# A change to a kernel

A Trainium2 kernel in Tile. Each change is traced through the code before it is run; then its result is given, and at the end why.

## The inputs

From the reference program:

~~~python
D_MODEL = 1024
BATCH = 1
SEQ = 512
DEPTH = 2
BLOCK_Q = 128
EPS = 1e-6
NEG_INF = -1e30
ROPE_THETA = 10000.0
MLA_HEADS = 8
MLA_Q_RANK = 256
MLA_KV_RANK = 128
MLA_NOPE = 64
MLA_ROPE = 32
MLA_QK = MLA_NOPE + MLA_ROPE
MLA_V = 64
SB_HEADS = 8
SB_DIM = 64
SB_WIDTH = SB_HEADS * SB_DIM
FOX_HEADS = 16
FOX_DIM = 64
FOX_WIDTH = FOX_HEADS * FOX_DIM
D_FF = ((8 * D_MODEL // 3 + 255) // 256) * 256
EVEN_IN = MLA_Q_RANK + MLA_KV_RANK + MLA_ROPE + 3 * SB_WIDTH
EVEN_OUT = MLA_HEADS * MLA_V + SB_WIDTH
ODD_IN = 3 * FOX_WIDTH + FOX_HEADS
ODD_OUT = FOX_WIDTH
DEPTH_2 = 1
N_MEM = 256
MLSTM_HEADS = 4
MLSTM_HEAD_DIM = D_MODEL // MLSTM_HEADS
MLSTM_DIM = MLSTM_HEADS * MLSTM_HEAD_DIM
MLSTM_CHUNK = 128
CONV_WIDTH = 4
SGU_GROUPS = 8
SGU_GROUP_DIM = D_MODEL // SGU_GROUPS
SGU_DIM = SGU_GROUPS * SGU_GROUP_DIM
SGU_CHUNK = 128
N_BRANCH = 2
IN_WIDTHS = (2 * MLSTM_DIM, MLSTM_DIM, MLSTM_DIM, MLSTM_HEADS, MLSTM_HEADS, SGU_DIM, SGU_DIM, N_BRANCH * D_MODEL)
def setup_inputs(seed=0):
    out = dict(first_inputs(seed))
    for name, value in second_inputs(seed + 1).items():
        if name != "x":
            out[name + "_2"] = value
    return out
def setup_inputs(seed=0):
    import zlib
    import numpy as np
    out = dict(_drawn_inputs(seed))
    spreads = {}
    factors = {'l0_mla_q_a_norm': 3.482,
     'l0_mla_q_norm': 2.677,
     'l0_mla_k_norm': 2.927,
     'norm_mix_g_2': 4.083,
     'b_gate_2': 8.0,
     'conv_b_2': 35.214,
     'mh_norm_g_2': 8.0,
     'sgu_norm_g_2': 5.923,
     'b_s_2': 5.2,
     'norm_x_g_2': 8.0,
     'norm_mem_g_2': 8.0,
     'norm_moe_g_2': 3.078,
     'b_rg_2': 29.988,
     'b_re_2': 19.912,
     'norm_f_g_2': 7.947}
    for name, (base, spread) in spreads.items():
        noise = np.random.default_rng([zlib.crc32(name.encode()), seed]).standard_normal(out[name].shape)
        drawn = base * np.exp(spread * noise) if base else spread * noise
        out[name] = __import__('jax').numpy.asarray(drawn.astype(out[name].dtype))
    for name, factor in factors.items():
        out[name] = (out[name] * factor).astype(out[name].dtype)
    return out
~~~

## The kernel

This version passes the check below. Parts that the changes do not touch are left out, as marked.

~~~python
from contextlib import ExitStack
import concourse.bass as bass
import concourse.tile as tile
from concourse import mybir
F32 = mybir.dt.float32
F32R = mybir.dt.float32r
BF = mybir.dt.bfloat16
I32 = mybir.dt.int32
U32 = mybir.dt.uint32
AF = mybir.ActivationFunctionType
ALU = mybir.AluOpType
AX = mybir.AxisListType
PSUM = bass.MemoryType.PSUM
D = 1024
# ... lines 15 to 28 left out
class K:
    def __init__(self, ctx, tc, a, o):
# ... lines 31 to 33 left out
        self.const = e(tc.tile_pool(name="const", bufs=1))
        self.rp = e(tc.tile_pool(name="rp", bufs=1))
        self.wstack = e(ExitStack())
        self.tmp = self.wstack.enter_context(tc.tile_pool(name="tmp", bufs=2))
        self.act = self.wstack.enter_context(tc.tile_pool(name="act", bufs=1))
        self.wp = self.wstack.enter_context(tc.tile_pool(name="wp", bufs=1))
        self.ps = e(tc.tile_pool(name="ps", bufs=4, space=PSUM))
        self.pt = e(tc.tile_pool(name="pt", bufs=2, space=PSUM))
        self.pa = e(tc.tile_pool(name="pa", bufs=2, space=PSUM))
# ... lines 43 to 47 left out
        nc.vector.tensor_scalar(self.ident[:], i[:], 0.0, None, op0=ALU.is_equal)
        self.identb = c.tile([128, 128], BF, name="identb")
        nc.vector.tensor_scalar(self.identb[:], i[:], 0.0, None, op0=ALU.is_equal)
        self.mask_q = c.tile([128, 128], BF, name="mask_q")
        nc.vector.tensor_scalar(self.mask_q[:], i[:], 0.0, -1e30, op0=ALU.is_gt, op1=ALU.mult)
        self.x = c.tile([128, 4, D], F32, name="x")
    def mark(self, name):
        pass
# ... lines 56 to 59 left out
    def mm(self):
        return self.ps.tile([128, 512], F32, name="mm", tag="mm")
    def tr(self):
        return self.pt.tile([128, 512], F32, name="tr", tag="tr")
    def wload(self, src, nk, C, raws=None):
        pieces = self.wpieces(src, nk, C, raws)
        p = next(pieces)
# ... lines 67 to 70 left out
    def wraw(self, src, k0, nk, C, eng=None):
        n = min(max(1, 2048 // C), nk - k0)
        raw = self.rp.tile([128, 2048], F32, name="raw", tag="raw", bufs=2)
        (eng or self.nc.sync).dma_start(raw[:, : n * C].rearrange("p (k c) -> p k c", c=C), src[:, k0:k0 + n, :])
        return raw
    def wpieces(self, src, nk, C, raws=None):
# ... lines 77 to 79 left out
        for k0 in range(0, nk, kb):
            n = min(kb, nk - k0)
            raw = raws.pop(0) if raws else self.wraw(src, k0, nk, C)
            for s0 in range(0, n, max(1, kb // 2)):
                m = min(max(1, kb // 2), n - s0)
                hi = self.wp.tile([128, 1024], F32R, name="whi", tag="whi", bufs=4)
                lo = self.wp.tile([128, 1024], F32R, name="wlo", tag="wlo", bufs=4)
                rr = raw[:, s0 * C:(s0 + m) * C]
                nc.scalar.copy(hi[:, : m * C], rr)
                nc.vector.tensor_tensor(out=lo[:, : m * C], in0=rr, in1=hi[:, : m * C].bitcast(F32), op=ALU.subtract)
                h3 = hi[:, : m * C].rearrange("p (k c) -> p k c", c=C)
                l3 = lo[:, : m * C].rearrange("p (k c) -> p k c", c=C)
# ... lines 92 to 101 left out
    def ws(self, *args, **kw):
        for _ in self.ws_steps(*args, **kw):
            pass
    def ws_steps(self, src, nk, C, hT, evac, N=512):
        nj = C // 128
        ps = [None] * nj
        for piece in self.wload(src, nk, C):
            for j in range(nj):
                if piece[0][0] == 0:
                    ps[j] = self.mm()
                for k, hi, lo in piece:
                    bh, bl = hT(k)
                    self.mm3(ps[j][:, :N], hi[:, j * 128:(j + 1) * 128], lo[:, j * 128:(j + 1) * 128], bh, bl, k == 0, k == nk - 1)
                if piece[-1][0] == nk - 1:
                    evac(j, ps[j])
                yield
    def narrow(self, src, hT, evac):
        nc = self.nc
        raw = self.rp.tile([128, 2048], F32, name="raw", tag="raw", bufs=2)[:, :256].rearrange("p (k c) -> p k c", c=32)
        both = self.wp.tile([128, 1024], F32R, name="whi", tag="whi", bufs=4)[:, :512].rearrange("p (k c) -> p k c", c=64)
        nc.sync.dma_start(raw, src)
        nc.scalar.copy(both[:, :, :32], raw)
        nc.vector.tensor_tensor(out=both[:, :, 32:], in0=raw, in1=both[:, :, :32].bitcast(F32), op=ALU.subtract)
        ps = self.mm()
        for k in range(8):
            for n in range(2):
                nc.tensor.matmul(ps[:64, :], both[:, k, :], hT(k)[n], start=k + n == 0, stop=k + n == 8)
        part = self.tmp.tile([128, D], F32, name="xn", tag="xn")[:64, :512]
        nc.scalar.copy(part, ps[:64, :])
        sel = self.tmp.tile([64, 36], F32, name="sel_n", tag="sel_n", bufs=1)
        nc.vector.tensor_reduce(out=sel[:, :32], in_=self.ident[:64, :64].rearrange("p (j f) -> p f j", f=32), op=ALU.add, axis=AX.X)
        nc.vector.tensor_copy(sel[:, 32:], sel[:, 4:8])
        ps = self.mm()
        nc.tensor.matmul(ps[:36, :], sel[:], part, start=True, stop=True)
        evac(0, ps)
    def ts(self, *args, **kw):
        for _ in self.ts_steps(*args, **kw):
            pass
    def ts_steps(self, src, nk, C, hT, evac, nt=4, first=False, last=False, whole=False, fine=False, bank=None, raws=None):
        ps = [None] * nt
        n = -(-nk // 2)
# ... lines 143 to 149 left out
        pieces = self.wload(src, nk, C, raws)
        for size in sizes:
            group = [kk for _ in range(size) for kk in next(pieces)]
            for t in range(nt):
                if group[0][0] == 0:
                    ps[t] = (bank or self.mm)()
                for k, hi, lo in group:
                    ah, al = hT(k)
                    sl = slice(t * 128, (t + 1) * 128)
                    self.mm3(ps[t][:, :C], ah[:, sl], al[:, sl], hi, lo, k == 0, k == nk - 1)
                    if (whole or fine) and k % 2 and k != group[-1][0]:
                        yield
                if group[-1][0] == nk - 1:
                    evac(t, ps[t])
                yield
    def rstd(self, out, ss, n, act=False):
        nc = self.nc
        w = ss.shape[-1]
        P = ss.shape[0]
        v = self.tmp.tile([128, 8], F32, name="rs_v", tag="rs_v")[:P, :w]
        r = self.tmp.tile([128, 8], F32, name="rs_r", tag="rs_r")[:P, :w]
        q = self.tmp.tile([128, 8], F32, name="rs_q", tag="rs_q")[:P, :w]
        tt = nc.vector.tensor_tensor
        nc.vector.tensor_scalar(v, ss, 1.0 / n, EPS, op0=ALU.mult, op1=ALU.add)
# ... lines 174 to 178 left out
        for i in range(1 if act else 3):
            if w == 1:
                nc.vector.scalar_tensor_tensor(q, r, v, r, op0=ALU.mult, op1=ALU.mult)
            else:
                tt(out=q, in0=r, in1=r, op=ALU.mult)
                tt(out=q, in0=q, in1=v, op=ALU.mult)
            nc.vector.tensor_scalar(q, q, -0.5, 1.5, op0=ALU.mult, op1=ALU.add)
            tt(out=out if act or i == 2 else r, in0=r, in1=q, op=ALU.mult)
    def bcast(self, src, n, name, pool=None, tag=None, eng=None, bufs=1):
        t = (pool or self.tmp).tile([128, n], F32, name=name, tag=tag or name, bufs=bufs)
        (eng or self.nc.gpsimd).dma_start(t[:], bass.AP(tensor=src.tensor, offset=src.offset, ap=[[0, 128], [1, n]]))
        return t
    def norm_tile(self, src, gb, n=D, act=True):
        nc = self.nc
        xn = self.tmp.tile([128, D], F32, name="xn", tag="xn")[:, :n]
        ss = self.tmp.tile([128, 1], F32, name="ss", tag="ss", bufs=4)
        nc.scalar.activation(xn, src, AF.Square, accum_out=ss[:])
        rs = self.tmp.tile([128, 1], F32, name="rs", tag="rs", bufs=4)
        self.rstd(rs[:], ss[:], n, act)
        nc.vector.scalar_tensor_tensor(xn, src, rs[:], gb, op0=ALU.mult, op1=ALU.mult)
        return xn
    def split_out(self, ps, hi, lo):
        self.nc.scalar.copy(hi, ps)
        self.nc.vector.tensor_tensor(out=lo, in0=ps, in1=hi.bitcast(F32), op=ALU.subtract)
    def to_T(self, src, nk, hi, lo, t):
        nc = self.nc
        for k0 in range(0, nk, 4):
            m = min(4, nk - k0)
            pt = self.tr()
            for k in range(m):
# ... lines 209 to 220 stand in the diff
        with self.tc.high_priority(offset=500):
            for t in range(4):
                xn[t] = self.norm_tile(self.x[:, t, :], gb[:])
                if not pinned:
                    self.to_T(xn[t], 8, hi, lo, t)
                elif t > 0:
                    self.to_T(xn[t - 1], 8, hi, lo, t - 1)
            if pinned:
                self.to_T(xn[3], 8, hi, lo, 3)
        self.nc = nc
        return lambda k: (hi[:, k], lo[:, k])
    def ffn(self, g, wgu, wdn):
        nc = self.nc
        gb = self.bcast(g, D, "gb")
        with self.tc.tile_pool(name="ff", bufs=1) as fp:
            def pair():
                return (fp.tile([128, 512], F32R, name="fhi", tag="fhi", bufs=13),
                        fp.tile([128, 512], F32R, name="flo", tag="flo", bufs=13))
            w0 = []
            for k0 in (0, 4):
                raw = self.rp.tile([128, 2048], F32, name="raw", tag="raw", bufs=2)
                nc.sync.dma_start(raw[:].rearrange("p (k c) -> p k c", c=512), wgu[0][:, k0:k0 + 4, :])
                for k in range(4):
# ... lines 244 to 250 stand in the diff
                    pg = {}
                    def evac(j, ps):
                        if j < 2:
                            sg = fp.tile([128, 512], F32, name="sg", tag="sg", bufs=3)
                            nc.scalar.activation(sg[:], ps[:], AF.Silu)
                            pg[j] = sg
                            return
                        sg = pg[j - 2]
                        hi, lo = pair()
                        nc.vector.tensor_tensor(out=sg[:], in0=sg[:], in1=ps[:], op=ALU.mult)
                        nc.scalar.copy(hi[:], sg[:])
                        nc.vector.tensor_tensor(out=lo[:], in0=sg[:], in1=hi[:].bitcast(F32), op=ALU.subtract)
                        hs.append((hi, lo))
                    if b == 0:
                        ps = [self.mm() for _ in range(4)]
                        for t in range(2):
                            sl = slice(t * 256, (t + 1) * 256)
                            for j in range(4):
                                js = slice(j * 128, (j + 1) * 128)
                                for k in range(8):
                                    bh, bl = hT(k)
                                    self.mm3(ps[j][:, sl], w0[k][0][:, js], w0[k][1][:, js], bh[:, sl], bl[:, sl], k == 0, k == 7)
                                if t == 1:
                                    evac(j, ps[j])
                    else:
                        self.ws(wgu[b], 8, 512, hT, evac)
                nk = 2 * (b1 - b0)
                for half in range(2):
                    def evac2(t, ps):
                        xs = self.x[:, t, half * 512:(half + 1) * 512]
                        nc.vector.tensor_tensor(out=xs, in0=xs, in1=ps[:], op=ALU.add)
                    self.ts(wdn[half][:, 2 * b0:2 * b1, :], nk, 512, lambda k: (hs[k][0][:], hs[k][1][:]), evac2, last=b0 > 0 and half == 1)
    def copy(self, i, out, src, scale=None):
        if i % 2:
            if scale is None:
                self.nc.vector.tensor_copy(out, src)
            else:
                self.nc.vector.tensor_scalar(out, src, scale, None, op0=ALU.mult)
        else:
            if scale is None:
                self.nc.scalar.copy(out, src)
            else:
                self.nc.scalar.mul(out, src, scale)
    def attn_steps(self, pool, pairs):
        nc = self.nc
        po = {}
        def logits(s):
# ... lines 298 to 301 left out
            for h in range(2):
# ... lines 303 to 309 left out
                nc.scalar.activation(p[:, :n], ps[:, :n], AF.Exp, bias=nm[:], accum_out=l[:])
# ... lines 311 to 314 left out
        def turn(s, ps):
            i = s % 4
            out = []
            for h, p in enumerate(ps):
# ... lines 319 to 323 left out
                self.copy(i + h, pT[:, :n], pt[:, :n])
                out.append(pT)
            return out
        def values(s, pTs):
            v, ohi, olo = pairs[s // 4][3:]
            i = s % 4
            if i == 0:
                po[s // 4] = self.mm()
# ... lines 332 to 347 left out
    def sb_head(self, pool, q, k, v, po):
        nc = self.nc
        sps = {}
        for kb in (3, 2, 1, 0):
            n = 512 - kb * 128
            z = self.mm()
# ... lines 354 to 373 left out
            else:
                xn = self.tmp.tile([128, 2, 512], F32R, name="xn", tag="xn")
                sph, spl = xn[:, 0], xn[:, 1]
                nc.vector.tensor_copy(sph[:, :n], sp[:, :n])
                nc.vector.tensor_tensor(out=spl[:, :n], in0=sp[:, :n], in1=sph[:, :n].bitcast(F32), op=ALU.subtract)
# ... lines 379 to 412 left out
    def rope(self, pool, x, t, H):
        nc = self.nc
        g = nc.gpsimd
        c = self.cos[:, t:t + 1, :].to_broadcast([128, H, 16])
        s = self.sin[:, t:t + 1, :].to_broadcast([128, H, 16])
        r1, r2 = x[:, :, 64:80], x[:, :, 80:96]
        m = [pool.tile([128, H, 16], F32, name=f"rp{i}", tag=f"rp{i}", bufs=2) for i in range(4)]
# ... lines 420 to 423 left out
        g.tensor_tensor(out=r1, in0=m[0][:], in1=m[1][:], op=ALU.subtract)
        g.tensor_tensor(out=r2, in0=m[2][:], in1=m[3][:], op=ALU.add)
    def heads_T(self, src, H, w, dst, t, scale=None):
        nc = self.nc
        for h0 in range(0, H, 4):
# ... lines 429 to 432 left out
            self.copy(t, dst[:w, h0:h0 + m, t * 128:(t + 1) * 128], pt[:w, : m * 128].rearrange("p (h c) -> p h c", c=128), scale)
# ... lines 434 to 436 left out
    def even_(self):
        nc, a, tc = self.nc, self.a, self.tc
        ex = tc.tile_pool
# ... lines 440 to 445 left out
        for t in range(4):
            sync.dma_start(self.x[:, t, :], x3[:, t, :])
            if t == 0:
                gb = self.bcast(a["l0_attn_norm"], D, "gb", eng=sync)
# ... lines 450 to 452 left out
        hT = self.norm_T(gb, True)
# ... lines 454 to 465 left out
        with ex(name="e_act", bufs=1) as ea:
# ... lines 467 to 472 left out
            with ex(name="e_pre", bufs=1) as ep:
# ... lines 474 to 484 left out
                self.mark("e.A")
                def ev_a(t, ps):
                    pj = ep.tile([128, 416], F32, name="pj", tag="pj", bufs=2)
                    nc.scalar.copy(pj[:], ps[:, :416])
# ... lines 489 to 491 left out
                    nc.scalar.activation(scr[:], pj[:, 384:], AF.Square, accum_out=krs[:, t:t + 1])
                    nc.vector.tensor_tensor(out=krr[:, t, 64:], in0=pj[:, 384:], in1=kg[:, 64:], op=ALU.mult)
                    self.rope(ep, krr[:, t:t + 1, :], t, 1)
                self.ts(a["w_a"], 8, 416, hT, ev_a, first=True, raws=raws)
                self.mark("e.MLAprep")
# ... lines 497 to 503 left out
                for g in range(2):
                    def ev_uq(t, ps):
                        x = ep.tile([128, 4, 96], F32, name="qtm", tag="qtm", bufs=4)
                        sc = ep.tile([128, 4, 96], F32, name="qsc", tag="qsc", bufs=2)
                        ss = ep.tile([128, 4], F32, name="ss4", tag="ss4", bufs=2)
# ... lines 509 to 518 left out
                    def ev_kv(t, ps):
                        x = ep.tile([128, 4, 96], F32, name="ktm", tag="qtm", bufs=4)
                        sc = ep.tile([128, 4, 96], F32, name="ksc", tag="qsc", bufs=2)
                        ss = ep.tile([128, 4], F32, name="ss4", tag="ss4", bufs=2)
# ... lines 523 to 552 left out
            with ex(name="e_at", bufs=1) as ep:
# ... lines 554 to 558 left out
                steps = self.attn_steps(ep, pairs)
                fill = rest
                for pr in range(4):
# ... lines 562 to 575 left out
                    for h in range(2):
                        hh = 2 * pr + h
# ... lines 578 to 586 left out
    def odd(self):
        nc, a, tc = self.nc, self.a, self.tc
        self.table("natural_log_exp_and_others")
        hT = self.norm_T(self.bcast(a["l1_attn_norm"], D, "gb"))
        with tc.tile_pool(name="o_act", bufs=1) as oa:
# ... lines 592 to 611 left out
            with tc.tile_pool(name="o_f", bufs=1) as of:
# ... lines 613 to 636 left out
            with tc.tile_pool(name="o_at", bufs=1) as ep:
                qk = {}
                def proj(b):
                    for n in "qk":
                        qk[n, b] = ep.tile([128, 4, 512], F32, name="f" + n, tag="f" + n, bufs=2)
                    def ev(t, ps):
                        x = tm[t % 2]
                        ss = ep.tile([128, 8], F32, name="ss8", tag="ss8", bufs=2)
# ... lines 645 to 649 left out
                        hs = slice(b * 4, b * 4 + 4)
# ... lines 651 to 683 left out
    def mixer(self):
        nc, a, tc = self.nc, self.a, self.tc
        g = nc.gpsimd
        tt = nc.vector.tensor_tensor
        stt = nc.vector.scalar_tensor_tensor
        self.table("natural_log_exp_and_others")
        hT = self.norm_T(self.bcast(a["m_norm_mix"], D, "gb"))
        with tc.tile_pool(name="m_act", bufs=1) as ma:
# ... lines 692 to 695 left out
            C = ma.tile([128, 4, 2, 257], F32, name="C", tag="C")
# ... lines 697 to 699 left out
            cb = ma.tile([128, 16], F32, name="cb")
# ... lines 701 to 711 left out
            with tc.tile_pool(name="m_if", bufs=1) as mi:
# ... lines 713 to 724 left out
                sel = mi.tile([4, 4], F32, name="sel")
# ... lines 726 to 773 left out
            with mw as mp:
                def conv(dst, blk):
                    def ev(j, ps):
                        T = blk * 4 + j
# ... lines 778 to 791 left out
                for c in range(4):
                    num = mp.tile([128, 4, 257], F32, name="num", tag="num", bufs=1)
                    ss = mp.tile([128, 4], F32, name="mss", tag="mss", bufs=2)
                    for h in range(4):
# ... lines 796 to 798 left out
                        E = mp.tile([128, 128], F32, name="E", tag="E", bufs=3)
# ... lines 800 to 829 left out
                    r = mp.tile([128, 4], F32, name="mr", tag="mr", bufs=2)
# ... lines 831 to 849 left out
                self.mark("m.sv")
                for blk in range(2):
# ... lines 852 to 854 left out
                    self.ts(a["m_w_sv"][blk], 8, 512, hT, ev_sv)
                self.mark("m.sgu")
                sgg = self.bcast(a["m_sgu_norm"], D, "gb")
                for t in range(4):
                    xs = vb[:, t, :]
                    sc = self.tmp.tile([128, D], F32, name="xn", tag="xn")
                    s1 = mp.tile([128, 1], F32, name="sgs", tag="sgs", bufs=2)
                    s2 = mp.tile([128, 1], F32, name="sgr", tag="sgr", bufs=2)
                    nc.scalar.activation(sc[:], xs, AF.Square, scale=0.5, accum_out=s1[:])
                    self.rstd(s2[:], s1[:], D)
                    nc.vector.tensor_scalar(s2[:], s2[:], 0.5, None, op0=ALU.mult)
                    stt(xs, xs, s2[:], sgg[:], op0=ALU.mult, op1=ALU.mult)
# ... lines 867 to 873 left out
                g.tensor_tensor(out=wsT[:], in0=wsT[:], in1=mk[:, None, :].to_broadcast([128, 8, 128]), op=ALU.mult)
# ... lines 875 to 879 left out
                self.mark("m.u")
                for blk in range(2):
# ... lines 882 to 887 left out
                    self.ts(a["m_w_u"][blk], 8, 512, hT, ev_u)
                def gate(w, dst, bias, after=None):
                    for blk in range(2):
                        if bias is not None:
                            gb = self.bcast(bias[blk * 512:(blk + 1) * 512], 512, *(("gb2", mp) if blk else ("gb",)))
                        def ev(t, ps):
# ... lines 894 to 896 left out
                            else:
                                tt(out=th[:], in0=ps[:], in1=gb[:], op=ALU.add)
                                nc.scalar.activation(th[:], th[:], AF.Tanh, scale=0.5)
                            d = dst(t)[:, blk * 512:(blk + 1) * 512]
                            stt(d, th[:], 1.0, d, op0=ALU.add, op1=ALU.mult)
                            if after:
                                after(blk, t)
                        self.ts(w[blk], 8, 512, hT, ev, last=after is not None)
                ya = lambda t: qT[:, t].rearrange("p a b -> p (a b)")
                self.mark("m.gates")
# ... lines 907 to 909 left out
                for blk, old in enumerate(("kT", "va")):
                    yT[blk] = ma.tile([128, 2, 4, 512], F32R, name=f"yT{blk}", tag=old)
# ... lines 912 to 916 left out
            self.cross_mem(ma.tile([128, 2, D], F32, name="mem", tag="C"))
            self.out_proj(a["m_w_out"], *[[yT[k // 4][:, i, k % 4] for k in range(8)] for i in range(2)])
    def cross_mem(self, mem):
# ... lines 920 to 922 left out
        xm = self.xstack.enter_context(self.tc.tile_pool(name="x_mem", bufs=1, side="right"))
# ... lines 924 to 926 left out
        gm = self.bcast(a["x_norm_mem"], D, "gb2", xm)
# ... lines 928 to 930 left out
    def cross(self, n1, n2, n3):
        nc, a, tc = self.nc, self.a, self.tc
        tt = nc.vector.tensor_tensor
        with tc.tile_pool(name="x_act", bufs=1) as xa:
            kT = xa.tile([128, 8, 256], F32, name="xkT")
            v = xa.tile([128, 2, D], F32, name="xv")
            qT = xa.tile([128, 8, 512], F32, name="xqT")
            mT = self.mT
            for b in range(2):
                self.ws(a["x_w_k"][b], 8, 512, mT, lambda j, ps: self.copy(j, kT[:, 4 * b + j, :], ps[:, :256]), N=256)
            for b in range(2):
                self.ts(a["x_w_v"][b], 8, 512, mT, lambda t, ps: self.copy(t, v[:, t, b * 512:(b + 1) * 512], ps[:]), nt=2)
            self.xstack.close()
            self.pieces, self.rings, self.next_piece = [], [], 0
            self.order = [(p, r) for p in range(16) for r in range(12)]
            self.total = n1 + n2 + n3
            self.n3 = n3 - 2
            self.ring(n1, "ring1", side="right")
            self.mark("x.q")
            hT = self.norm_T(self.bcast(a["x_norm_x"], D, "gb"))
            for b in range(2):
                self.ws(a["x_w_q"][b], 8, 512, hT, lambda j, ps: self.copy(j, qT[:, 4 * b + j, :], ps[:]))
            ohi, olo = self.new_T()
            self.mark("x.attn")
            def logits(s):
# ... lines 956 to 962 left out
                p = xa.tile([128, 256], F32, name="xp", tag="xp", bufs=5)
                l = xa.tile([128, 1], F32, name="xl", tag="xl", bufs=4)
                nc.scalar.activation(p[:], ps[:, :256], AF.Exp, bias=nm[:], scale=0.0625, accum_out=l[:])
# ... lines 966 to 968 left out
            def values(s, p):
                h, i = s // 4, s % 4
                if i == 0:
                    po[h] = [self.mm(), self.mm()]
# ... lines 973 to 975 left out
                pT = xa.tile([128, 256], F32, name="xpT", tag="xp", bufs=5)
                self.copy(i, pT[:], pt[:, :256])
# ... lines 978 to 989 left out
        self.ring(n2, "ring2", side="right")
        self.x_out = a["x_w_o"], [ohi[:, k] for k in range(8)], [olo[:, k] for k in range(8)]
    def piece(self):
# ... lines 993 to 1001 left out
        t = pool.tile([128, 2048], F32, name="raw", tag=tag, bufs=n)[:].rearrange("p (a b) -> p a b", a=2)
# ... lines 1003 to 1020 left out
    def ring(self, n, name, pool=None, **kw):
        self.rings.append((n, pool or self.ctx.enter_context(self.tc.tile_pool(name=name, bufs=1, **kw)), name if pool else "ring"))
        for i in range(n):
            self.piece()
    def moe(self, out):
        nc, a, tc = self.nc, self.a, self.tc
        g = nc.gpsimd
        tt = nc.vector.tensor_tensor
        stt = nc.vector.scalar_tensor_tensor
# ... lines 1030 to 1032 left out
        T, E = 64, 32
        ma = e(tc.tile_pool(name="moe_a", bufs=1, side="right"))
        code = ma.tile([128, 4, E], F32, name="code")
# ... lines 1036 to 1043 left out
        io = ma.tile([128, 128], F32, name="io")
# ... lines 1045 to 1051 left out
        g.iota(io[:], pattern=[[1, 128]], base=1, channel_multiplier=0, allow_small_or_imprecise_dtypes=True)
        nc.gpsimd.dma_start(gc[:], a["e_norm_c"])
        pe = Pinned(nc.tensor, tc)
        def gather(sel, early=()):
            xe = []
            def rows(ps, k0, ts_, flat=False):
                for k in range(2):
                    ks = slice((k0 + k) * 128, (k0 + k + 1) * 128)
                    for t in ts_:
                        for i in range(2):
                            pe.matmul(ps[:, k * 256:(k + 1) * 256], hs[t][i][:, ks], sel(t), start=t + i == 0 and not (flat and k), stop=t + i == 4, skip_group_check=flat)
            first = [self.at() for _ in early[:2]]
            for ts_ in early:
                for k0, ps in zip((0, 2), first):
                    rows(ps, k0, ts_, True)
                yield xe
            for k0 in range(0, 8, 2):
                if first:
                    ps = first.pop(0)
                    rows(ps, k0, (3,), True)
                else:
                    ps = self.at()
                    rows(ps, k0, range(4))
                xe.append(xp.tile([128, 2, 256], F32, name="xe", tag="xe", bufs=4))
                for k in range(2):
                    o, col = ps[:, k * 256:(k + 1) * 256], gc[:, k0 + k:k0 + k + 1]
                    if k0 % 4:
                        ts(xe[-1][:, k, :], o, col, None, op0=ALU.mult)
                    else:
                        nc.scalar.mul(xe[-1][:, k, :], o, col)
                yield xe
        with tc.tile_pool(name="moe_r", bufs=1, side="right") as mr:
            def T_(shape, name, dt=F32):
                return mr.tile(shape, dt, name=name)
            bias = self.bcast(a["e_b"], 36, "e_bias", mr)
            wr = T_([128, 8, 36], "wr")
            nc.gpsimd.dma_start(wr[:], a["e_w_r"])
            pair, part = T_([128, 36], "pair"), T_([128, 128], "part")
            tt(out=pair[:], in0=self.ident[:, :36], in1=self.ident[:, T:T + 36], op=ALU.add)
            g.memset(part[:], 0.0)
            L = T_([128, 4, 36], "L")
            rs = T_([128, 4], "rs")
            sb = T_([128, 128], "strict_b", BF)
            ob = T_([128, 128], "ones_b", BF)
            nc.vector.tensor_scalar(sb[:], self.jp[:], 0.0, None, op0=ALU.is_gt)
            g.memset(ob[:], 1.0)
            desc = T_([128, E], "desc")
            ts(desc[:], io[:, :E], -1.0, E + 1.0, op0=ALU.mult, op1=ALU.add)
            tt(out=wr[:], in0=wr[:], in1=gc[:, :, None].to_broadcast([128, 8, 36]), op=ALU.mult)
            self.tmp = mr
            sel = ma.tile([128, 4, 2, 128], F32R, name="sel", tag="sel", bufs=1)
            def route(t):
                xt = self.x[:, t, :]
                ss = mr.tile([128, 1], F32, name="ss", tag="ss", bufs=4)
                hT = mr.tile([128, 8, 128], F32, name="rhT", tag="rhT", bufs=2)
                for k0 in (0, 4):
                    pt = self.tr()
                    for k in range(4):
                        nc.tensor.transpose(pt[:, k * 128:(k + 1) * 128], xt[:, (k0 + k) * 128:(k0 + k + 1) * 128], self.ident[:])
                    self.copy(k0 // 4 if t < 2 else 0, hT[:, k0:k0 + 4, :], pt[:].rearrange("p (k c) -> p k c", c=128))
                nc.scalar.activation(sel[:].rearrange("p t a s -> p (t a s)"), xt, AF.Square, accum_out=ss[:])
                self.rstd(rs[:, t:t + 1], ss[:], D, True)
                yield
                ps = self.at()
                for k in range(8):
                    nc.tensor.matmul(ps[k % 2 * T:k % 2 * T + 36, :128], wr[:, k, :], hT[:, k, :], start=k < 2, stop=k > 5)
                for i, p in enumerate((slice(0, 36), slice(T, T + 36))):
                    self.copy(i, part[p, :], ps[p, :128])
                yield
                nc.tensor.matmul(ps[:, 128:164], part[:], pair[:], start=True, stop=True)
                stt(L[:, t, :], ps[:, 128:164], rs[:, t:t + 1], bias[:], op0=ALU.mult, op1=ALU.add)
            self.mark("out_proj")
            for _ in self.out_steps(*self.x_out, 0, 0, 8):
                pass
            ways = [route(t) for t in range(4)]
# ... lines 1127 to 1151 stand in the diff
                red(out=m[:, r], in_=v, op=ALU.max, axis=AX.X)
                for t in range(r.start, r.stop):
                    stt(q[:, t], v[:, t - r.start], m[:, t:t + 1], desc[:, :n], op0=ALU.is_equal, op1=ALU.mult)
                red(out=j[:, r], in_=q[:, r], op=ALU.max, axis=AX.X)
                tt(out=q[:, r], in0=desc[:, None, :n].to_broadcast([128, r.stop - r.start, n]), in1=bc(j[:, r], n), op=ALU.is_equal)
            gm, v1, v2, jx = (T_([128, 4], n) for n in ("gm", "v1", "v2", "jx"))
            og, pen = (T_([128, 4, 4], n) for n in ("og", "pen"))
            em, o1, o2, cnt = (T_([128, 4, E], n) for n in ("em", "o1", "o2", "cnt"))
            cb = T_([128, 4, E], "cnt_b", BF)
            def choose(r):
                first_max(L[:, r, 0:4], 4, r, gm, og, jx)
                ts(pen[:, r], og[:, r], 2e30, -1e30, op0=ALU.mult, op1=ALU.add)
                for t in range(r.start, r.stop):
                    tt(out=em[:, t].rearrange("p (g j) -> p g j", j=8), in0=L[:, t, 4:36].rearrange("p (g j) -> p g j", j=8), in1=pen[:, t, :, None].to_broadcast([128, 4, 8]), op=ALU.min)
                first_max(em[:, r], E, r, v1, o1, jx)
                stt(em[:, r], o1[:, r], -2e30, em[:, r], op0=ALU.mult, op1=ALU.add)
# ... lines 1168 to 1184 stand in the diff
            nc.scalar.activation(ex[:], ex[:], AF.Exp)
            red(out=pg[:], in_=ex[:], op=ALU.add, axis=AX.X)
            nc.vector.reciprocal(pg[:], pg[:])
            tt(out=e2[:], in0=v2[:], in1=v1[:], op=ALU.subtract)
            nc.scalar.activation(e2[:], e2[:], AF.Exp)
            ts(dn[:], e2[:], 1.0, None, op0=ALU.add)
            nc.vector.reciprocal(dn[:], dn[:])
            tt(out=dn[:], in0=dn[:], in1=pg[:], op=ALU.mult)
            tt(out=e2[:], in0=e2[:], in1=dn[:], op=ALU.mult)
            tt(out=dn[:], in0=dn[:], in1=rs[:], op=ALU.mult)
            tt(out=e2[:], in0=e2[:], in1=rs[:], op=ALU.mult)
            tt(out=o1[:], in0=o1[:], in1=bc(dn, E), op=ALU.mult)
            tt(out=o2[:], in0=o2[:], in1=bc(e2, E), op=ALU.mult)
            tt(out=gate[:, :, :, 0:2], in0=o1[:].rearrange("p t (a b) -> p t a b", b=2), in1=o2[:].rearrange("p t (a b) -> p t a b", b=2), op=ALU.add)
            nc.vector.tensor_copy(gate[:, :, :, 2], bc(rs, E // 2))
            pc = self.at()
            for u in range(4):
                nc.tensor.matmul(pc[:, :E], ob[:], cb[:, u, :], start=u == 0, stop=u == 3)
            nc.vector.tensor_copy(tot[:], pc[:, :E])
        self.table("silu_and_others")
        mp = e(tc.tile_pool(name="moe_w", bufs=1, side="right", reuse_waits="tile"))
        self.mp, self.xp = mp, xp
        def hidden(pg, pu, gs, r, n=1):
            sg = mp.tile([128, 512], F32, name="sg", tag="sgm", bufs=1)
            nc.scalar.activation(sg[:], pg[:], AF.Silu, scale=r)
            for c in range(n):
                sl = slice(c * 512 // n, (c + 1) * 512 // n)
                stt(sg[:, sl], sg[:, sl], gs, pu[:, sl], op0=ALU.mult, op1=ALU.mult)
            return sg
        def turn(sg, n=1):
            hT = mp.tile([128, 4, 128], F32, name="hT", tag="hT", bufs=1)
            flat = hT[:].rearrange("p f s -> p (f s)")
            for c in range(n):
                pt = self.mm()
                sl = slice(c * 512 // n, (c + 1) * 512 // n)
                for f in range(sl.start, sl.stop, 128):
                    pe.transpose(pt[:, f:f + 128], sg[:, f:f + 128], self.ident[:])
                nc.scalar.copy(flat[:, sl], pt[:, sl])
            return hT
        def scatter(sel, cols, n):
            pt = self.tr()
            for t in range(4):
                pe.transpose(pt[:, t * 128:(t + 1) * 128], sel(t).bitcast(F32), self.ident[:])
            sT = mp.tile([128, 512], F32R, name="sT", tag="sT", bufs=2)
            nc.scalar.copy(sT[:], pt[:])
            pc = self.tr()
            for t in range(4):
                pe.matmul(pc[:, :n], sel(t).bitcast(F32), cols(t), start=t == 0, stop=t == 3)
# ... lines 1233 to 1235 left out
        def split_y(i, py):
            y = [mp.tile([128, 512], F32R, name=f"y{n}{i}", tag=f"y{n}" if i == 0 else t, bufs=1) for n, t in (("h", "hT"), ("l", "sgm"))]
            self.split_out(py[:], y[0][:], y[1][:])
            return slice(i * 512, (i + 1) * 512), y[0][:], y[1][:]
        def quarters(y):
            sl, yh, yl = y
            return [(slice(sl.start + c, sl.start + c + 256), yh[:, c:c + 256], yl[:, c:c + 256]) for c in (0, 256)]
# ... lines 1243 to 1253 left out
        def block_rows(j):
# ... lines 1255 to 1259 left out
            o3 = oh[:, None, :E].to_broadcast([128, 4, E])
            tt(out=pr_[:], in0=code[:], in1=o3, op=ALU.mult)
            red(out=cj[:], in_=pr_[:], op=ALU.add, axis=AX.X)
            ts(cj[:], cj[:], oh[:, E:E + 1], None, op0=ALU.subtract)
# ... lines 1264 to 1267 left out
            sel = ma.tile([128, 4, 128], F32R, name="sel_j", tag="sel", bufs=1)
            tt(out=sel[:], in0=cj[:, :, None].to_broadcast([128, 4, 128]), in1=io[:, None, :].to_broadcast([128, 4, 128]), op=ALU.is_equal)
            xe = []
            for i in range(2):
                xs = mp.tile([128, 512], F32, name="xs_j", tag=("yh", "yl")[i], bufs=1)
                ps = self.at()
                sl = slice(i * 512, (i + 1) * 512)
                for t in range(4):
                    pe.matmul(ps[:], sel[:, t, :], hs[t][0][:, sl], start=t == 0, stop=False)
                    pe.matmul(ps[:], sel[:, t, :], hs[t][1][:, sl], start=False, stop=t == 3)
                self.copy(i, xs[:], ps[:])
# ... lines 1279 to 1281 left out
                k4 = slice(4 * i, 4 * i + 4)
                xe.append(xp.tile([128, 4, 128], F32, name="xe_j", tag="xe", bufs=4))
                tt(out=xe[i][:], in0=pt[:].rearrange("p (k s) -> p k s", s=128), in1=gc[:, k4, None].to_broadcast([128, 4, 128]), op=ALU.mult)
            return (xe,) + scatter(lambda t: sel[:, t, :], lambda t: gj[:, t, :], 2)
        def block(rows, weights):
            xe, sT, gs = rows
            pg, pu = self.mm(), self.mm()
            for k in range(0, 8, 2):
                w = weights(k // 2)
                for kk in range(2):
                    for o, c in ((pg, 0), (pu, 512)):
                        pe.matmul(o[:], xe[k // 4][:, k % 4 + kk, :], w[:, kk, c:c + 512], start=k + kk == 0, stop=k + kk == 7)
            sg = hidden(pg, pu, gs[:, 0:1], gs[:, 1:2])
            hT = turn(sg)
            ys = []
            for i in range(2):
                py = self.mm()
                w = weights(4 + i)[:].rearrange("p a (b c) -> p (a b) c", c=512)
                for f in range(4):
                    pe.matmul(py[:], hT[:, f, :], w[:, f], start=f == 0, stop=f == 3)
                ys.append(split_y(i, py))
            return sT, ys
        def split():
# ... lines 1305 to 1310 left out
            stt(few[:, 0], to2[:, :, 1], 64.0, few[:, 0], op0=ALU.is_gt, op1=ALU.mult)
# ... lines 1312 to 1315 left out
            ts(few[:, 1], rowi[:].to_broadcast([128, h]), 32.0, 1 / 32, op0=ALU.is_lt, op1=ALU.mult)
            tt(out=second[:], in0=few[:, 0], in1=few[:, 1], op=ALU.mult)
            stt(second[:], rowi[:].to_broadcast([128, h]), 64.0, second[:], op0=ALU.is_ge, op1=ALU.add)
            tt(out=w[:], in0=code[:], in1=cap[:, None, :].to_broadcast([128, 4, E]), op=ALU.is_le)
            tt(out=slot[:], in0=code[:], in1=w[:], op=ALU.mult)
            s1, s2 = (slot[:].rearrange("p t (a b) -> p t a b", b=2)[:, :, :, i] for i in range(2))
            w2 = w[:, :, :h]
            stt(w2, s1, 1.0, few[:, 0:1].to_broadcast([128, 4, h]), op0=ALU.is_ge, op1=ALU.mult)
# ... lines 1324 to 1328 left out
        def further():
            q = xp.tile([128, 16, E], F32, name="ov_q", tag="xe", bufs=4)[:]
            tmp = mp.tile([128, 5, E], F32, name="ov", tag="pr_j", bufs=1)[:]
            nb, cum, one, ej, bj, cj = tmp[:, 0], tmp[:, 1], tmp[:, 2], tmp[:, 3, :16], tmp[:, 3, 16:], tmp[:, 4, :16]
            g.memset(one, 1.0)
            tt(out=cum, in0=tot[:], in1=cap[:], op=ALU.subtract)
            ts(nb, cum, 0.0, None, op0=ALU.is_gt)
            for i in (1, 2, 3):
                stt(nb, cum, 128.0 * i, nb, op0=ALU.is_gt, op1=ALU.add)
            nc.vector.tensor_tensor_scan(cum, one, nb, 0.0, op0=ALU.mult, op1=ALU.add)
            j16 = io[:, :16, None].to_broadcast([128, 16, E])
            tt(out=q, in0=cum[:, None, :].to_broadcast([128, 16, E]), in1=j16, op=ALU.is_lt)
            red(out=ej, in_=q, op=ALU.add, axis=AX.X)
            ts(ej, ej, float(E - 1), 1.0, op0=ALU.min, op1=ALU.add)
            tt(out=ohb[:, :, :E], in0=io[:, None, :E].to_broadcast([128, 16, E]), in1=ej[:, :, None].to_broadcast([128, 16, E]), op=ALU.is_equal)
            tt(out=nb, in0=cum, in1=nb, op=ALU.subtract)
            tt(out=q, in0=ohb[:, :, :E], in1=nb[:, None, :].to_broadcast([128, 16, E]), op=ALU.mult)
            red(out=bj, in_=q, op=ALU.add, axis=AX.X)
            tt(out=q, in0=ohb[:, :, :E], in1=cap[:, None, :].to_broadcast([128, 16, E]), op=ALU.mult)
            red(out=cj, in_=q, op=ALU.add, axis=AX.X)
            tt(out=bj, in0=io[:, :16], in1=bj, op=ALU.subtract)
            stt(cj, bj, 128.0, cj, op0=ALU.mult, op1=ALU.add)
# ... lines 1351 to 1358 left out
        def quad(Q):
            sel = ma.tile([128, 4, 2, 128], F32R, name="sel", tag="sel", bufs=1)
            for t in range(4):
                for p in range(2):
                    c0 = 4 * Q + 2 * p
                    ts(sel[:, t, p], io[:], slot[:, t, c0:c0 + 1], None, op0=ALU.is_equal)
                    stt(sel[:, t, p], io[:], slot[:, t, c0 + 1:c0 + 2], sel[:, t, p].bitcast(F32), op0=ALU.is_equal, op1=ALU.add)
            return sel, gather(lambda t: sel[:, t].rearrange("p a s -> p (a s)"))
        def pair(P, sel):
            sT, gs = scatter(lambda t: sel[:, t, P % 2], lambda t: gate[:, t, P, :], 3)
            if P < 2:
                nc.vector.tensor_copy(gs[T:, 0:1], gs[T:, 1:2])
            else:
                ts(gs[:, 1:2], gs[:, 1:2], gs[:, 0:1], second[:, P:P + 1], op0=ALU.subtract, op1=ALU.mult)
                tt(out=gs[:, 0:1], in0=gs[:, 0:1], in1=gs[:, 1:2], op=ALU.add)
            return sT, gs
        def parts(P):
            if P < 2:
                return [(0, T, slice(0, 1)), (T, T, slice(1, 2))]
            x = nc.values_load(regs[0:1, 33 + P:34 + P], engines=[mybir.EngineType.PE], min_val=0, max_val=1)
            return [(0, 32, bass.ds(x, 1)), (32, 32, slice(0, 1)), (64, 64, slice(1, 2))]
        last = iter(())
        def over():
            ws = [self.place() for _ in range(2)]
            n_over = nc.values_load(regs[0:1, 0:1], min_val=0, max_val=15)
            with tc.For_i(0, n_over, 1) as j:
# ... lines 1385 to 1389 left out
                for _ in self.finish(combine(sT, quarters(ys[0]) + quarters(ys[1])), 0):
                    pass
        for P in range(16):
            Q, pr = P // 2, P % 2
            if P == 15:
                norm = self.final(out, pe, fc, ones)
                next(norm)
            self.mark(f"moe{Q}.{pr}")
            runs = parts(P)
            pg, pu = self.mm(), self.mm()
            for k in range(8):
                if k % 2 == 0:
                    next(last, None)
                    next(last, None)
                w = take()
                for o, c in ((pg, 0), (pu, 512)):
                    for s0, n, h in runs:
                        pe.matmul(o[s0:s0 + n, :], xe[k // 2][:, k % 2, 128 * pr + s0:128 * pr + s0 + n], w[:, h, c:c + 512], start=k == 0, stop=k == 7)
                self.piece()
                if not pr and k in (0, 2, 4):
                    next(steps, None)
                if P == 15 and k in (1, 2):
                    next(norm)
                if P == 0 and k == 6:
                    cols = pair(0, sel)
            sT, gs = cols
            sg = hidden(pg, pu, gs[:, 0:1], gs[:, 2:3], 1 + P // 15)
            if pr and Q < 7:
                xe = next(steps)
            if not pr:
                cols = pair(P + 1, sel)
            hT = turn(sg, 1 + P // 15)
            if P == 15:
                self.table("natural_log_exp_and_others")
            if pr and Q < 7:
                next(steps)
                cols = pair(P + 1, sel)
            if P == 0:
                split()
            if not pr and Q < 7:
                sel, steps = quad(Q + 1)
# ... lines 1431 to 1448 left out
                    y = [xp.tile([128, 256], F32R, name=f"y{n}x", tag="xe", bufs=4)[:] for n in "hl"]
# ... lines 1450 to 1460 left out
    def place(self):
        n, pool, tag = self.rings[0]
        return pool.tile([128, 2, D], F32, name="ring", tag=tag, bufs=n)
    def final(self, out, pe, gain, ones):
        nc, mp = self.nc, self.mp
        self.o_ss = mp.tile([128, 4, 4], F32, name="fss")
        self.tmp = mp
# ... lines 1468 to 1471 left out
        gb = self.place()
# ... lines 1473 to 1481 left out
    def finish(self, steps, i):
        nc, ss = self.nc, self.o_ss
        tt = nc.vector.tensor_tensor
# ... lines 1485 to 1513 left out
    def out_proj(self, w, hi, lo, done=(0, 0)):
# ... lines 1515 to 1613 left out
~~~

## The check

Each version is built for the chip and then run in the instruction-level simulator with its race detector on. The run must end, and the outputs must be finite and agree with the reference within bounds. A version can fail by a data race, a semaphore race, a deadlock, NaN or inf, wrong values, a read of memory that it has not written, or a refusal by the build. The simulator fills memory that was never written with NaN and refuses most reads of bytes that still belong to an earlier tile. Tile gives a tile its slot at its first write; tiles of one tag take their slots in the order in which the code first writes them, while other ready work may be reordered; a deadlock over slots is found when the kernel is built.

## Change 1, to the kernel above

~~~diff
--- before.py
+++ after.py
@@ -209,12 +209,12 @@
                 nc.tensor.transpose(pt[:, k * 128:(k + 1) * 128], src[:, (k0 + k) * 128:(k0 + k + 1) * 128], self.ident[:])
             p3 = pt[:, : m * 128].rearrange("p (k c) -> p k c", c=128)
             self.split_out(p3, hi[:, k0:k0 + m, t * 128:(t + 1) * 128], lo[:, k0:k0 + m, t * 128:(t + 1) * 128])
-    def new_T(self, nk=8, N=512):
-        hi = self.act.tile([128, nk, N], F32R, name="hThi", tag="hThi")
-        lo = self.act.tile([128, nk, N], F32R, name="hTlo", tag="hTlo")
+    def new_T(self, pool=None):
+        hi = (pool or self.act).tile([128, 8, 512], F32R, name="hThi", tag="hThi")
+        lo = (pool or self.act).tile([128, 8, 512], F32R, name="hTlo", tag="hTlo")
         return hi, lo
-    def norm_T(self, gb, pinned=False):
-        hi, lo = self.new_T()
+    def norm_T(self, gb, pinned=False, pool=None):
+        hi, lo = self.new_T(pool)
         nc, xn = self.nc, {}
         if pinned:
             self.nc = Engines(nc, scalar=Pinned(self.nc.scalar, self.tc))
@@ -244,7 +244,7 @@
                     hi, lo = pair()
                     self.split_out(raw[:, k * 512:(k + 1) * 512], hi[:], lo[:])
                     w0.append((hi, lo))
-            hT = self.norm_T(gb)
+            hT = self.norm_T(gb, pool=fp)
             for (b0, b1) in ((0, 6), (6, 11)):
                 hs = []
                 for b in range(b0, b1):
@@ -1127,25 +1127,6 @@
             for i, _ in enumerate(self.out_steps(*self.x_out, 1, 0, 8, last=True, fine=True)):
                 if 6 < i < 13:
                     next(ways[(i - 7) // 3], None)
-            self.mark("router")
-            for t in range(4):
-                if t < 3:
-                    next(ways[t + 1], None)
-                for _ in ways[t]:
-                    pass
-            for way in ways:
-                for _ in way:
-                    pass
-            self.ring(2, "raw", self.rp)
-            self.wstack.close()
-            hx = e(tc.tile_pool(name="moe_h", bufs=1, reuse_waits="tile"))
-            xp = e(tc.tile_pool(name="moe_x", bufs=1, reuse_waits="tile"))
-            hs = [[hx.tile([128, D], F32R, name=f"h{n}{t}") for n in "hl"] for t in range(4)]
-            for t in range(4):
-                xt, (hh, hl) = self.x[:, t, :], hs[t]
-                self.copy(t < 2, hh[:], xt)
-                (nc.vector if t == 1 else g).tensor_tensor(out=hl[:], in0=xt, in1=hh[:].bitcast(F32), op=ALU.subtract)
-            self.ring(self.n3, "ring3")
             def bc(t, n):
                 return t[:, :, None].to_broadcast([128, t.shape[1], n])
             def first_max(v, n, r, m, q, j):
@@ -1168,17 +1149,39 @@
                 first_max(em[:, r], E, r, v2, o2, jx)
                 tt(out=cb[:, r], in0=o1[:, r], in1=o2[:, r], op=ALU.add)
                 tt(out=cnt[:, r], in0=o1[:, r], in1=o2[:, r], op=ALU.add)
+            def place(r):
+                choose(r)
+                pr = self.mm()
+                for t in range(r.start, r.stop):
+                    for u in range(t + 1):
+                        pe.matmul(pr[:, t * E:(t + 1) * E], (sb if u == t else ob)[:], cb[:, u, :], start=u == 0, stop=u == t)
+                stt(code[:, r], pr[:, r.start * E:r.stop * E].rearrange("p (t e) -> p t e", e=E), 1.0, cnt[:, r], op0=ALU.add, op1=ALU.mult)
+                for t in range(r.start, r.stop):
+                    tt(out=sel[:, t].rearrange("p a (b s) -> p (a b) s", s=T), in0=code[:, t, :4][:, :, None].to_broadcast([128, 4, T]), in1=io[:, None, :T].to_broadcast([128, 4, T]), op=ALU.is_equal)
+            self.mark("router")
+            for t in range(4):
+                if t < 3:
+                    next(ways[t + 1], None)
+                for _ in ways[t]:
+                    pass
+                if t == 1:
+                    with tc.high_priority(offset=200):
+                        place(slice(0, 2))
+            self.ring(2, "raw", self.rp)
+            self.wstack.close()
+            hx = e(tc.tile_pool(name="moe_h", bufs=1, reuse_waits="tile"))
+            xp = e(tc.tile_pool(name="moe_x", bufs=1, reuse_waits="tile"))
+            hs = [[hx.tile([128, D], F32R, name=f"h{n}{t}") for n in "hl"] for t in range(4)]
+            for t in range(4):
+                xt, (hh, hl) = self.x[:, t, :], hs[t]
+                self.copy(t < 2, hh[:], xt)
+                (nc.vector if t == 1 else g).tensor_tensor(out=hl[:], in0=xt, in1=hh[:].bitcast(F32), op=ALU.subtract)
+            self.ring(self.n3, "ring3")
             with tc.high_priority(offset=200):
                 steps = gather(lambda t: sel[:, t].rearrange("p a s -> p (a s)"), ((0, 1), (2,)))
-                for r in (slice(0, 2), slice(2, 3), slice(3, 4)):
-                    choose(r)
-                    pr = self.mm()
-                    for t in range(r.start, r.stop):
-                        for u in range(t + 1):
-                            pe.matmul(pr[:, t * E:(t + 1) * E], (sb if u == t else ob)[:], cb[:, u, :], start=u == 0, stop=u == t)
-                    stt(code[:, r], pr[:, r.start * E:r.stop * E].rearrange("p (t e) -> p t e", e=E), 1.0, cnt[:, r], op0=ALU.add, op1=ALU.mult)
-                    for t in range(r.start, r.stop):
-                        tt(out=sel[:, t].rearrange("p a (b s) -> p (a b) s", s=T), in0=code[:, t, :4][:, :, None].to_broadcast([128, 4, T]), in1=io[:, None, :T].to_broadcast([128, 4, T]), op=ALU.is_equal)
+                xe = next(steps)
+                for r in (slice(2, 3), slice(3, 4)):
+                    place(r)
                     xe = next(steps)
             ex, pg, e2, dn = pen, gm, jx, v1
             tt(out=ex[:], in0=L[:, :, 0:4], in1=bc(gm, 4), op=ALU.subtract)
~~~

### Trace

1. The diff, in order.
 - `new_T` loses `nk, N` and takes `pool`. The tiles stay [128, 8, 512] F32R, tags `hThi`/`hTlo`.
 - `norm_T` gains `pool` and passes it on.
 - `ffn` calls `norm_T(gb, pool=fp)`, so 2 × 16 KiB per partition move into the `ff` pool.
 - In `moe`, the router drain, `self.ring(2, "raw", ...)`, `wstack.close()`, `hx`, `xp`, `hs` and ring3 move below the definitions of `bc`, `first_max` and `choose`.
 - A function `place(r)` holds the former loop body: `choose`, PSUM tile `pr` (tag `mm`), `code[:, r]`, `sel[:, t]`.
 - `place(slice(0, 2))` is now called inside the drain loop at `t == 1`. The later section calls `next(steps)`, then `place` for 2:3 and 3:4.

2. `new_T` signature. Do the printed callers still fit? `ohi, olo = self.new_T()` in `cross` passes nothing, and `norm_T` passes only the pool. The former defaults were 8 and 512, which equal the literals. Callers in left-out lines cannot be checked.

3. `ff` space. `fhi` and `flo` take 26 × 2048 = 53248 bytes, `sg` 3 × 2048 = 6144, and the new pair 2 × 16384 = 32768, giving 92160. Printed neighbours: `x` 16384, `raw` 16384, `whi`+`wlo` 8 × 4096 = 32768, `act` 32768 if it keeps its tags, `xn` 8192, `gb` 4096. The sum is 202752. The Trainium skill's SBUF page gives about 208 KiB usable, so about 10,000 bytes remain for the small constants and scratch. Those printed include `ident` 512, `identb` 256, `mask_q` 256, `sel_n` 144 and a few `rs_*` tiles. Other `const` or `tmp` tiles may be in left-out lines, so the total cannot be completed. The printed part fits, which leaves a residual risk and no finding.

4. Lifetime of the moved hT. Is it read after `fp` closes? Its readers are `hT(k)` in the `b == 0` branch and in `self.ws(...)`, all inside the `with`. The lambda is not kept, and writes by `to_T` precede those reads in trace order.

5. Names in the early `place`. `choose`, `first_max`, `sb`, `ob`, `cb`, `cnt`, `code`, `io`, `pe` and `desc` exist before the drain loop. `self.mm` uses pool `ps`, which is not part of `wstack`. `hs` and `xp` are needed by `gather`, whose body first runs at `xe = next(steps)`, after both are bound. The method `self.place()` used in `over` is an attribute and is not shadowed by the local name. `T_` allocates in `mr`, still open.

6. PSUM in `place(slice(0, 2))`. For t = 0, u = 0 uses `sb` with start and stop. For t = 1, u = 0 uses `ob` with start, then u = 1 uses `sb` with stop. Columns are 0:32 and 32:64. The groups run one after the other, so t = 1's `start` clears bits after group 0 has finished and leaves its data. The single calls 2:3 and 3:4 write columns 64:96 and 96:128 of fresh tiles and read those same columns.

7. Inputs of the early `choose(0:2)`. It reads `L[:, 0:2]`. Who has written it? In the `out_steps` loop, i = 7, 8, 9 gives index 0 and i = 10, 11, 12 gives index 1. Each route has two yields, so three calls run it to its end, `stt(L[:, t, :], ...)` included. `ways[0]` and `ways[1]` are finished there, provided the loop has at least 13 steps; otherwise the drain at t = 0 and t = 1 finishes them before `place`. The input is valid either way.

8. State of the remaining routes. The largest index in that loop is (12 − 7) // 3 = 1. So `ways[2]` and `ways[3]` have not started when the drain begins.

9. The drain by hand.
 - t = 0: `next(ways[1], None)` has nothing left or advances route 1, then `ways[0]` is empty.
 - t = 1: `next(ways[2], None)` runs route 2 to its first yield, `ways[1]` is finished, then `place(slice(0, 2))` runs.
 - t = 2: `next(ways[3], None)` runs route 3 to its first yield, then `ways[2]` finishes.
 - t = 3: `ways[3]` finishes.

10. What does route 3's first part write? It contains `nc.scalar.activation(sel[:].rearrange("p t a s -> p (t a s)"), xt, AF.Square, accum_out=ss[:])`. The output is the whole `sel` tile, 4 × 2 × 128 = 1024 elements, used as scratch for the squares of `self.x[:, 3, :]`. Route 2 does the same before `place`, which is harmless. Route 3 does it after `place` has stored its one-hot rows in `sel[:, 0]` and `sel[:, 1]`.

11. Could `high_priority(offset=200)` or scheduling put the square first? Dependencies are recorded from the traced accesses. `place` writes `sel[:, 0:2]` before route 3's square writes the same bytes, so the square must come second. Priority moves ready work only and cannot reverse that overlap. The tile is the same object, so no slot change separates them either.

12. Is `sel[:, 0:2]` rewritten before use? The later calls are `place(slice(2, 3))` and `place(slice(3, 4))`, which write only `sel[:, 2]` and `sel[:, 3]`. In the removed loop `slice(0, 2)` was processed after all four routes had drained, so its rows came last. Now nothing restores them.

13. Readers. The first `next(steps)` runs `rows(ps, k0, (0, 1), True)` with `sel(0)` and `sel(1)`, elements 0:256 and 256:512 of the squares of token tile 3. The matmuls multiply `hs[0]` and `hs[1]` by these instead of zeros and ones. All four `xe` tiles of quad 0 carry the result, since the later k0 also use `range(4)`. `pair(0, sel)` and `pair(1, sel)` transpose the same rows, so the scatter for token tiles 0 and 1 is also mixed by squares.

14. Kind of failure. The bytes are written and owned, and Tile orders the writers and readers, so neither a race nor an unwritten read arises. The squares are finite, so the matmul and Silu chain has no evident source of NaN. `code` and `cnt` are separate tiles and stay correct, so the overflow handling is unaffected.

15. Remaining place: the number of `next(steps)` calls. There were three before (0:2, 2:3, 3:4), and now one plus two. The two early groups and the first k0 pair are consumed as before, with tile 3's rows placed before `rows(ps, k0, (3,), True)`.

16. Forecast. The overwrite of `sel[:, 0:2]` by route 3's Square is certain on every schedule and corrupts expert inputs and outputs for quad 0. The `ff` space is the only earlier risk, and the printed bytes fit. Finite wrong outputs are expected.

Verdict before the run: it gives wrong values (chance of passing: 4 in 100).

### Result

The version produced NaN or inf.

~~~text
NonfiniteError: dt.float32@x_87_set:[[4096, 128], [1, 256]]_acted has 32678 nonfinite elements, 99.725341796875%
~~~

## Trying a fix

Step 10 names the fault. In the message, [4096, 128] is `self.x`'s row and partitions, [1, 256] a quarter of D. Of 32768 elements 32678 are nonfinite, likely a left-out Square in `finish` overflowing. Route 3's first part must be traced before `place(slice(0, 2))`.

~~~diff
--- before.py
+++ after.py
@@ -1161,9 +1161,10 @@
             self.mark("router")
             for t in range(4):
-                if t < 3:
+                if t < 2:
                     next(ways[t + 1], None)
                 for _ in ways[t]:
                     pass
                 if t == 1:
+                    next(ways[3], None)
                     with tc.high_priority(offset=200):
                         place(slice(0, 2))
~~~

All four squares now precede the one-hot writes into `sel`, and the early `place` remains. At t = 2 route 3 stays at its first yield, so the shared `part` serves route 2 and then route 3. Two `rhT` tiles are live, as its two buffers allow, and no space is added. The residual risk is a second fault hidden by the nonfinite values, or the unprinted part of the `ff` space, although the build passed. Chance of passing: 88 in 100.

The patched version passed the check.

The pass confirms that tracing route 3's square before `place(slice(0, 2))` cures the overwrite; the patched version was not run on a chip. It does not confirm the overflow in `finish`, a guess at left-out lines. "Route 3's first part must be traced before" is too strong: separate scratch for the square, if space allows, would also remove this overwrite. Given up: `place` no longer precedes that square, and routes 2 and 3 interleave less after it.

## Why change 1 failed

Where later steps of a loop overwrite a tile's bytes as scratch, a result put into those bytes before the last of those steps is lost to any reader that comes after it. Tile keeps the traced order of overlapping writes, so the last writer's bytes are what the gather reads. Before the change every row was placed after all routes had drained. A chip executing the changed order would use the same corrupted rows (not run); whether it also shows NaN is not settled.

The trace in hindsight. Step 14 went wrong, and step 16 inherited it: "The squares are finite, so the matmul and Silu chain has no evident source of NaN." Finite inputs were taken to give finite outputs, with no bound on their growth. Steps 10 to 13 had the overwrite right.

The printed code shows the growth. For token tiles 0 and 1, `xe` sums token values times squares, about the third power. `hidden` multiplies two projections of it and applies `gs` both inside the Silu and outside, and `gs` there includes gate values times squares. `sT` carries squares again. The inputs have large factors, such as 35.214 on `conv_b_2` and 8.0 on several norms, so `x` need not be small. An overflow gives inf, and `split_out` subtracts a value from its own copy, which turns inf into NaN. This made NaN or inf a serious candidate, though the magnitudes of `x` are not printed, so the choice between nonfinite and finite wrong values could only be weighed.

Step 3's space doubt did not materialise: the patched version keeps that `ff` allocation and passes.

To carry over. When work is moved ahead of a loop's remaining trips, check whether those trips use its result tile as scratch. When a selection matrix is replaced by data, follow the powers and any value-minus-copy split before predicting finite output.
